# A change to a kernel

A Trainium2 kernel in Tile. Each change is traced through the code before it is run; then its result is given, and at the end why.

## The inputs

From the reference program:

~~~python
D_MODEL = 1024
BATCH = 1
SEQ = 512
DEPTH = 1
M_HEADS = 4
M_HEAD_DIM = D_MODEL // (2 * M_HEADS)
M_CHUNK = 64
CONV_W = 4
A_HEADS = 8
A_KV_GROUPS = 2
A_HPG = A_HEADS // A_KV_GROUPS
A_HEAD_DIM = D_MODEL // (2 * A_HEADS)
CMP_BLOCK = 32
CMP_STRIDE = 16
SEL_BLOCK = 64
SEL_TOP_N = 16
WINDOW = 512
Q_BLOCK = 128
FORCED_BONUS = 1e3
NUM_BUCKETS = 32
MAX_DISTANCE = 128
N_EXPERTS = 32
TOP_K = 4
D_EXPERT = D_MODEL
SWIGLU_LIMIT = 7.0
SWIGLU_ALPHA = 1.702
EXPERT_ROWS = 128
EPS = 1e-6
D_MIX = M_HEADS * M_HEAD_DIM + A_HEADS * A_HEAD_DIM
SPLIT_SIZES = (
    M_HEADS * M_HEAD_DIM,
    M_HEADS * M_HEAD_DIM,
    M_HEADS * M_HEAD_DIM,
    M_HEADS * M_HEAD_DIM,
    M_HEADS,
    M_HEADS,
    A_HEADS * A_HEAD_DIM,
    A_KV_GROUPS * A_HEAD_DIM,
    A_KV_GROUPS * A_HEAD_DIM,
    A_KV_GROUPS * A_HEAD_DIM,
    A_KV_GROUPS * A_HEAD_DIM,
    A_KV_GROUPS * A_HEAD_DIM,
    A_KV_GROUPS * A_HEAD_DIM,
    A_HEADS * 3,
)
D_IN = sum(SPLIT_SIZES)
def setup_inputs(seed: int = 0) -> dict:
    key = jax.random.key(seed)
    ks = jax.random.split(key, 24)
    nrm = lambda k, shape, s: jax.random.normal(k, shape, jnp.float32) * s
    L = DEPTH
    gate_base = jnp.concatenate([jnp.zeros((M_HEADS,), jnp.float32),
                                 jnp.linspace(3.0, 6.0, M_HEADS, dtype=jnp.float32)])
    return {
        "x": nrm(ks[0], (BATCH, SEQ, D_MODEL), 1.0),
        "c": nrm(ks[1], (BATCH, D_MODEL), 1.0),
        "w_ada": nrm(ks[2], (L, D_MODEL, 6 * D_MODEL), 0.5 * D_MODEL ** -0.5),
        "b_ada": nrm(ks[3], (L, 6 * D_MODEL), 0.02),
        "g_pre_mix": 1.0 + nrm(ks[4], (L, D_MODEL), 0.05),
        "g_post_mix": 1.0 + nrm(ks[5], (L, D_MODEL), 0.05),
        "g_pre_ffn": 1.0 + nrm(ks[6], (L, D_MODEL), 0.05),
        "g_post_ffn": 1.0 + nrm(ks[7], (L, D_MODEL), 0.05),
        "w_in": nrm(ks[8], (L, D_MODEL, D_IN), D_MODEL ** -0.5),
        "b_gates": gate_base + nrm(ks[9], (L, 2 * M_HEADS), 0.1),
        "conv_qk": nrm(ks[10], (L, CONV_W, 2 * M_HEADS * M_HEAD_DIM), CONV_W ** -0.5),
        "w_cmp_k": nrm(ks[11], (L, CMP_BLOCK, A_HEAD_DIM, A_HEAD_DIM), (CMP_BLOCK * A_HEAD_DIM) ** -0.5),
        "w_cmp_v": nrm(ks[12], (L, CMP_BLOCK, A_HEAD_DIM, A_HEAD_DIM), (CMP_BLOCK * A_HEAD_DIM) ** -0.5),
        "pos_cmp_k": nrm(ks[13], (L, CMP_BLOCK, A_HEAD_DIM), 0.1),
        "pos_cmp_v": nrm(ks[14], (L, CMP_BLOCK, A_HEAD_DIM), 0.1),
        "rel_bias": nrm(ks[15], (NUM_BUCKETS, A_HEADS), 0.5),
        "w_out": nrm(ks[16], (L, D_MIX, D_MODEL), D_MIX ** -0.5),
        "w_router": nrm(ks[17], (L, D_MODEL, N_EXPERTS), D_MODEL ** -0.5),
        "b_router": nrm(ks[18], (L, N_EXPERTS), 0.01),
        "w_up": nrm(ks[19], (L, N_EXPERTS, D_MODEL, 2 * D_EXPERT), D_MODEL ** -0.5),
        "b_up": nrm(ks[20], (L, N_EXPERTS, 2 * D_EXPERT), 0.01),
        "w_down": nrm(ks[21], (L, N_EXPERTS, D_EXPERT, D_MODEL), D_EXPERT ** -0.5),
        "b_down": nrm(ks[22], (L, N_EXPERTS, D_MODEL), 0.01),
    }
def setup_inputs(seed=0):
    import zlib
    import numpy as np
    out = dict(_drawn_inputs(seed))
    spreads = {}
    factors = {'g_post_ffn': 4.154, 'pos_cmp_k': 8.0, 'b_router': 3.367, 'b_up': 8.0, 'b_down': 8.0}
    for name, (base, spread) in spreads.items():
        noise = np.random.default_rng([zlib.crc32(name.encode()), seed]).standard_normal(out[name].shape)
        drawn = base * np.exp(spread * noise) if base else spread * noise
        out[name] = __import__('jax').numpy.asarray(drawn.astype(out[name].dtype))
    for name, factor in factors.items():
        out[name] = (out[name] * factor).astype(out[name].dtype)
    return out
~~~

## The kernel

This version passes the check below. Parts that the changes do not touch are left out, as marked.

~~~python
import math
from contextlib import ExitStack
import numpy as np
import concourse.bass as bass
import concourse.tile as tile
from concourse import mybir
F32 = mybir.dt.float32
F32R = mybir.dt.float32r
BF16 = mybir.dt.bfloat16
I32 = mybir.dt.int32
U32 = mybir.dt.uint32
AF = mybir.ActivationFunctionType
OP = mybir.AluOpType
AX = mybir.AxisListType
PSUM = bass.MemoryType.PSUM
DRAM = bass.MemoryType.DRAM
S = 512
D = 1024
NQ = 4
KT = 8
E = 32
NEG = -1e30
OOB = 1 << 14
# ... lines 24 to 35 stand in the diff
    for kd in KINDS:
        steps.append((SLOTS[kd], len(caps)))
        caps += SLOTS[kd]
    by = [*range(E0), *sorted(range(E0, E), key=lambda x: -caps[x])]
    assert len(caps) == E and KINDS.count("X") == 1 and KINDS[-1] == "S"
    return steps, [by.index(x) for x in range(E)], [caps[x] for x in by]
C_ID, C_IO, C_E, C_R, C_P0, C_J, C_KY, C_KP, C_K = 0, 128, 256, 288, 320, 321, 325, 357, 358
C_TI, C_TS, C_NM, C_VR, C_N = 0, 128, 256, 384, 385
def _const_main():
# ... lines 45 to 54 left out
    key = np.where(np.arange(32) < E0, 2.0 ** (22 - np.arange(32)), -np.arange(32))
# ... lines 56 to 73 left out
def mm3(nc, out, lh, ll, rh, rl, start, stop):
    nc.tensor.matmul(out, lhsT=lh, rhs=rh, start=start, stop=False)
    nc.tensor.matmul(out, lhsT=lh, rhs=rl, start=False, stop=False)
    nc.tensor.matmul(out, lhsT=ll, rhs=rh, start=False, stop=stop)
class K:
    def __init__(self, tc, A, dbg=None):
        self.tc, self.nc, self.A, self.dbg = tc, tc.nc, A, dbg or {}
# ... lines 81 to 90 stand in the diff
        self.last = self.nc.sync.dma_start(dst, src)
def emit(tc, A, dbg=None, stop_at=99):
    nc = tc.nc
    k = K(tc, A, dbg)
    es = ExitStack()
    cpool = es.enter_context(tc.tile_pool(name="const", bufs=1))
    dram = es.enter_context(tc.tile_pool(name="dram", bufs=1, space=DRAM))
    wpool = es.enter_context(tc.tile_pool(name="wts", bufs=5, side="right"))
    pk = ExitStack()
    kpool = pk.enter_context(tc.tile_pool(name="kw", bufs=1, side="right"))
    p1 = ExitStack()
    ps = p1.enter_context(tc.tile_pool(name="ps", bufs=2, space=PSUM))
    k.sp = p1.enter_context(tc.tile_pool(name="small", bufs=1))
    keep = p1.enter_context(tc.tile_pool(name="keep", bufs=8))
    mp = p1.enter_context(tc.tile_pool(name="mp", bufs=3))
    yp = p1.enter_context(tc.tile_pool(name="yp", bufs=9))
    pb = ExitStack()
    b2 = pb.enter_context(tc.tile_pool(name="b2", bufs=1))
    BUFS = {"r": NR, "P0": 8, "r2": 8, "hx": NX, "yt": 9, "L": 6, "P": 8}
    nb = [0]
    def t2(name, dt=F32, shape=(128, 512), tag="r"):
        nb[0] += 1
        pool = (kpool if tag in ("L", "P", "r2") else keep if tag == "P0" else yp if tag == "yt" else
                opool if tag in ("scr", "scr2", "h2", "hT2") else b2)
        return pool.tile(list(shape), dt, name=f"{name}_{nb[0]}", tag=tag, bufs=BUFS[tag])
    def pst(name, tag="z", shape=(128, 512)):
        nb[0] += 1
        return ps.tile(list(shape), F32, name=f"{name}_{nb[0]}", tag=tag)
# ... lines 119 to 124 left out
    ident = cst[:, C_ID:C_ID + 128]
# ... lines 126 to 150 left out
        pz = pst("bias", "s")
# ... lines 152 to 159 left out
        for kk in range(KT):
# ... lines 161 to 170 left out
        src = pb.rearrange("p (b j r) -> p j b r", b=4, j=4)[:, :, :, 0]
        dst = modT[:, part * 16:(part + 1) * 16].rearrange("p (j b) -> p j b", j=4)
        bias = prmT[:, R_BADA + part * 16:R_BADA + (part + 1) * 16].rearrange("p (j b) -> p j b", j=4)
        nc.vector.tensor_tensor(dst, src, bias, op=OP.add)
# ... lines 175 to 180 left out
        for _ in range(2):
# ... lines 182 to 198 left out
        nc.scalar.activation(r, t, AF.Exp, scale=-0.5)
# ... lines 200 to 219 left out
    for kk in range(KT):
        pz = pst("xT", "t")
# ... lines 222 to 227 left out
    def wchunk(name, segs, nk=KT, pools=None, after=None):
        W = sum(b - a for a, b in segs)
        res = []
        for k0 in range(0, KT, nk):
            pr_, ph_, pl_ = pools[k0 // nk] if pools else (wpool,) * 3
            raw = pr_.tile([128, nk, W], F32, name=f"{name}r{k0}", tag="w")
# ... lines 234 to 238 left out
            hi = ph_.tile([128, nk, W], F32R, name=f"{name}h{k0}", tag="w")
            lo = pl_.tile([128, nk, W], F32R, name=f"{name}l{k0}", tag="w")
# ... lines 241 to 252 left out
    for kk in range(KT):
# ... lines 254 to 262 left out
    y4 = dram.tile([S * 4, D], F32, name="y4")
# ... lines 264 to 283 left out
        pz = pst("zn", tag)
        sl = slice(q * 128, (q + 1) * 128)
        for kk in range(KT):
# ... lines 287 to 292 left out
        pz = pst("zt", "z")
        sl = slice(cb * 128, (cb + 1) * 128)
        for kk in range(KT):
# ... lines 296 to 298 left out
    def vm_of(w, half, after=None):
        res = []
# ... lines 301 to 313 left out
    nc.gpsimd.dma_start(bg, bass.AP(tensor=A["b_gates"].tensor, offset=A["b_gates"].offset, ap=[[0, 128], [1, 8]]))
# ... lines 315 to 325 left out
    nc.scalar.activation(lf, lf, AF.Exp, scale=-1.0)
# ... lines 327 to 353 left out
    def m_max():
        pu, pgr = pst("pu", "t"), pst("pgr", "t")
# ... lines 356 to 361 left out
        st = 1
# ... lines 363 to 368 left out
        cm = ur[cur]
# ... lines 370 to 416 left out
    def m_head(h):
# ... lines 418 to 442 left out
        for b in range(NQ):
# ... lines 444 to 450 left out
            dn = k.sp.tile([128, 2], F32, name=f"dn{h}{b}", tag="dn", bufs=4)
# ... lines 452 to 464 left out
        for nm, src in (("k", A["pos_cmp_k"]), ("v", A["pos_cmp_v"])):
# ... lines 466 to 474 left out
    def cmp_kv():
        wc = {}
        for nm, src in (("k", A["w_cmp_k"]), ("v", A["w_cmp_v"])):
            wc[nm] = mp.tile([128, 2, 8, 64], F32, name="wc" + nm, tag="w")
# ... lines 479 to 481 left out
        for j, nm in enumerate(("k", "v")):
# ... lines 483 to 582 left out
    def a_branch(h, g, br, tag):
# ... lines 584 to 586 left out
        for q in range(NQ):
# ... lines 588 to 592 left out
            nc.vector.tensor_tensor_reduce(out=Ls[q], in0=pS[:, :N], in1=big[h][:, 384 - 128 * q:384 - 128 * q + N],
                                           scale=-1.0, scalar=3e38, op0=OP.add, op1=OP.min,
# ... lines 595 to 612 left out
    def a_head(h):
# ... lines 614 to 616 left out
        first = True
        for br in range(2):
            for kt in range(NQ):
                for x in range(2):
                    nc.tensor.matmul(pY[:, kt * 128:512], lhsT=V[kt][:, br, g].rearrange("p a d -> p (a d)"),
                                     rhs=PT[br][TILE[kt]][x][:, cols(kt, kt, NQ)], start=first, stop=False)
                    first = False
# ... lines 624 to 635 left out
    def yw(kps):
        for kp in kps:
            raw, hi, lo = (wpool.tile([128, 2, D], dt, name=f"wo{n}{kp}", tag="w")
# ... lines 639 to 643 left out
    def ysp(kk, tag="hx"):
# ... lines 645 to 648 left out
    def y_mm(q, j, kks, tag):
        py = pst("y", tag)
        sl = slice(q * 128, (q + 1) * 128)
        sj = slice(j * 512, (j + 1) * 512)
        for kk in kks:
# ... lines 654 to 709 left out
    nc.gpsimd.dma_start(br_, bass.AP(tensor=A["b_router"].tensor, offset=A["b_router"].offset, ap=[[0, 128], [1, 32]]))
# ... lines 711 to 726 left out
    for kk in range(4):
# ... lines 728 to 735 left out
    for kk in range(4, 7):
# ... lines 737 to 742 left out
    pz = pst("crow", "z")
    for kk in range(KT):
# ... lines 745 to 762 left out
    h2d = dram.tile([S, D], F32, name="h2d")
# ... lines 764 to 766 left out
    def y_sum(q, kks):
        for j in range(2):
            y = P0[q, j]
            py = y_mm(q, j, kks, "sz"[j])
# ... lines 771 to 773 left out
    def norm(i, qs):
        s_ = k.sp.tile([128, len(qs)], F32, name=f"ss{i}{qs[0]}")
# ... lines 776 to 781 left out
    def x_mid(q):
        pl = plg[q // 2][:, q % 2 * 32:q % 2 * 32 + 32]
        for j in range(2):
            xs = xm[q][:, j * 512:(j + 1) * 512]
# ... lines 786 to 814 left out
    rt = es.enter_context(tc.tile_pool(name="rt", bufs=1, side="right"))
    w2pool = es.enter_context(tc.tile_pool(name="w2", bufs=NW - 5, side="right"))
    raws = []
    def rawtile(shape):
        p_ = w2pool if 0 < len(raws) % NW <= NW - 5 else wpool
        raws.append(p_.tile(shape, F32, name=f"raw{len(raws)}", tag="w"))
        return raws[-1]
    def up_w(src, kk, q=nc.sync):
        raw = rawtile([128, 2048])
        q.dma_start(raw, src[kk * 128:(kk + 1) * 128, :])
        return raw
    ahead = [up_w(A["w_up"][0, n // KT], n % KT) for n in range(NW - 1)]
    xg0 = rt.tile([128, D], F32, name="xg0")
# ... lines 828 to 843 left out
    def route(qs):
# ... lines 845 to 856 left out
        last = nc.vector.tensor_reduce(mb[:, sl], eoh[:, 0], op=OP.max, axis=AX.X)
        nc.vector.tensor_tensor(eoh[:, 1].rearrange("p n e j -> p (n e) j"), eoh[:, 0].rearrange("p n e j -> p (n e) j"),
                                cst[:, C_J:C_J + 4][:, None, :].to_broadcast([128, n * 32, 4]), op=OP.mult)
        nc.vector.tensor_reduce(tab[:, sl, 2], eoh[:, 1], op=OP.max, axis=AX.X)
        return last
# ... lines 862 to 869 left out
    for qs in ((0, 1), (2, 3)):
        last = route(qs)
        with tc.issue_after(last.ins):
# ... lines 873 to 875 left out
    if stop_at <= 4:
        po_.close(); p1.close(); es.close(); return
# ... lines 878 to 886 left out
                            op=OP.mult)
    nc.vector.tensor_copy(cnt, pp_[:, 128:160])
    nc.vector.tensor_tensor(g4, v8[:, :, 0:4], v8[:, :, 0:1].to_broadcast([128, NQ, 4]), op=OP.subtract)
    nc.scalar.activation(g4, g4, AF.Exp)
    nc.vector.tensor_reduce(gs4, g4, op=OP.add, axis=AX.X)
    nc.vector.reciprocal(gs4, gs4)
    nc.vector.tensor_tensor(g4, g4, gs4[:, :, None].to_broadcast([128, NQ, 4]), op=OP.mult)
# ... lines 894 to 900 stand in the diff
    sel = ep.tile([64, 2, 32], F32R, name="sel")
    for i in range(2):
        o = slice(32 * i, 32 * i + 32)
        nc.vector.tensor_copy(sel[o, 0], cst[o, C_ID + 32 * i:C_ID + 32 * i + 32])
# ... lines 905 to 911 stand in the diff
        for c, tg, src in ((0, "y", up_[:, 0:1024]), (1024, "l", up_[:, 1024:2048]), (2048, "y", dn_)):
            raw = ep.tile([64, 1024], F32, name=f"braw{c}", tag=tg)
            for r in (0, 32):
                nc.gpsimd.dma_start(raw[r:r + 32], src)
            if c == 1024:
                nc.gpsimd.tensor_scalar(raw, raw, 1.0, 1.0, op0=OP.add, op1=OP.mult)
            o = bt[0:64, c:c + 1024]
            nc.scalar.activation(o, raw, AF.Copy)
            nc.gpsimd.tensor_tensor(o[32:64], raw[32:64], o[32:64].bitcast(F32), op=OP.subtract)
    def indices(sets, tag):
        n = len(sets)
        pz = pq.tile([128, n, 4], F32, name=f"slot{tag}", tag="t")
        for i, parts in enumerate(sets):
            ohb = rt.tile([128, NQ, 128], BF16, name=f"oh{tag}{i}", tag="ohb", bufs=2)
            for pos_, vals, a, b in parts:
                nc.vector.tensor_tensor(ohb[:, :, a:b], cst[:, C_IO:C_IO + b - a][:, None, :].to_broadcast([128, NQ, b - a]),
                                        pos_[:, :, None].to_broadcast([128, NQ, b - a]), op=OP.is_equal)
                for q in range(NQ):
                    nc.tensor.matmul(pz[a:b, i, 0:3], lhsT=ohb[:, q, a:b], rhs=vals[:, q], start=(q == 0), stop=(q == 3))
        sv = rt.tile([128, n, 3], F32, name="sv" + tag, tag="sv", bufs=2)
        nc.vector.tensor_copy(sv, pz[:, :, 0:3])
        ti = rt.tile([128, n], I32, name="ti" + tag, tag="ti", bufs=3)
        di = rt.tile([128, n], I32, name="di" + tag, tag="di", bufs=3)
        nc.vector.scalar_tensor_tensor(ti, sv[:, :, 0], float(OOB), sv[:, :, 1], op0=OP.add, op1=OP.add)
        last = nc.vector.scalar_tensor_tensor(di, ti, 4.0, sv[:, :, 2], op0=OP.mult, op1=OP.add)
        return ti, di, last
    def half_w(src, c, k2):
        raw = rawtile([128, 2, 2, 512])
        for r in range(2):
            k.load(raw[:, r], src[(2 * k2 + r) * 128:(2 * k2 + r + 1) * 128, :].rearrange(
                "p (h c n) -> p h c n", h=2, c=2)[:, :, c, :])
        return raw
    def dn_w(src, c):
# ... lines 945 to 976 stand in the diff
    def mm_w(outs, xT, kk, ws, first, j=None, last=False):
        if j is not None:
            x = xT[0][:, kk, 128 * j:128 * j + 128]
            for c in range(2):
                for o, w in zip(outs, ws):
                    nc.tensor.matmul(o, lhsT=x, rhs=w[c], start=first and c == 0, stop=last and c == 1)
            return
        xh, xl = xT[0][:, kk, 0:128], xT[0][:, kk, 128:256]
        for o, (wh, wl) in zip(outs, ws):
            nc.tensor.matmul(o, lhsT=xh, rhs=wh, start=first, stop=False)
        for o, (wh, wl) in zip(outs, ws):
            nc.tensor.matmul(o, lhsT=xl, rhs=wh, start=False, stop=False)
        for o, (wh, wl) in zip(outs, ws):
            nc.tensor.matmul(o, lhsT=xh, rhs=wl, start=False, stop=False)
    def mm_b(outs, sel_, c0):
# ... lines 992 to 1024 stand in the diff
        nc.vector.scalar_tensor_tensor(l, pg_, 7.0, l, op0=OP.min, op1=OP.mult)
    def act_end(l, sg):
        nc.vector.scalar_tensor_tensor(l, sg, SG7, l, op0=OP.min, op1=OP.mult)
# ... lines 1028 to 1114 stand in the diff
        nc.gpsimd.tensor_copy(byx[:, :, 0], posm)
        nc.gpsimd.tensor_copy(byx[:, :, 1], tab[:, :, 2])
        bxT = bx[0:64, 256:768]
        key = ep.tile([128, 2, 32], F32, name="key")
        one = ep.tile([128, 2], F32, name="keycol")
        pz = ptile("byx", "t")
        for h in range(4):
# ... lines 1122 to 1128 left out
        rank = one[:, 1:2]
        nc.vector.tensor_reduce(rank, key[:, 1], op=OP.add, axis=AX.X)
        nc.vector.tensor_scalar(sel[:, 1], cst[0:64, C_R:C_R + 32], rank[0:64], None, op0=OP.is_equal)
        perm = ep.tile([64, 2, 32], F32, name="perm")
        nc.gpsimd.memset(perm, 0.0)
        for i in range(2):
            o = slice(32 * i, 32 * i + 32)
            nc.vector.tensor_copy(perm[o, i], sel[o, 1].bitcast(F32))
        for q in range(NQ):
            nc.tensor.transpose(pz[0:64, 1, q * 128:(q + 1) * 128], byx[:, q].rearrange("p a e -> p (a e)"), ident)
        nc.scalar.activation(bxT, pz[0:64, 1], AF.Copy)
        yield
        nc.tensor.matmul(pz[:, 0, 32:64], lhsT=cst[0:32, C_P0:C_P0 + 1].to_broadcast([32, 128]), rhs=perm[0:32, 0],
                         start=True, stop=True)
        xi = ep.tile([1, 64], I32, name="xi")
        nc.vector.tensor_copy(xi[:, 0:32], pz[0:1, 0, 32:64])
# ... lines 1145 to 1148 left out
        pos2 = rt.tile([128, NQ, 33], F32, name="pos2")
        tab2 = rt.tile([128, NQ, 3, 32], BF16, name="tab2")
# ... lines 1151 to 1159 left out
    def more(rank, xi):
# ... lines 1161 to 1172 left out
        pz = pq.tile([128, 512], F32, name="capr", tag="t")
# ... lines 1174 to 1183 left out
        for st in (1, 2, 4, 8, 16):
# ... lines 1185 to 1198 left out
        nc.vector.tensor_reduce(xt_[:, 3:4], xb[:, 1], op=OP.add, axis=AX.X)
        nc.vector.tensor_tensor(xt_[:, 1:2], xt_[:, 1:2], xt_[:, 3:4], op=OP.add)
        nc.vector.tensor_copy(xt_[:, 2:3], pend[:, 31:32])
        xrow = ep.tile([128, 2, XB], F32, name="xrow")
        for c in range(2):
            pz = pq.tile([128, 512], F32, name=f"xrow{c}", tag="t")
            nc.tensor.transpose(pz[:, 0:128], xt_[:, c:c + 1].to_broadcast([128, 128]), ident)
            nc.vector.tensor_copy(xrow[:, c], pz[:, 0:XB])
        nc.vector.tensor_copy(xi[:, 32:32 + XB], xrow[0:1, 0])
        nc.vector.tensor_copy(xi[:, 60:61], xt_[0:1, 2:3])
        nc.vector.tensor_scalar(xi[:, 61:62], xt_[0:1, 2:3], 1.0, None, op0=OP.min)
        selx = ep.tile([128, XB], F32, name="selx")
        k32 = ep.tile([128, 1], F32, name="k32")
        for i in range(4):
            o = slice(32 * i, 32 * i + 32)
            nc.vector.tensor_scalar(k32[o], cst[o, C_P0:C_P0 + 1], -32.0 * i, None, op0=OP.add)
        nc.vector.tensor_scalar(selx, xrow[:, 0], k32, None, op0=OP.is_equal)
        return selx, xrow
    def wsrc(e, dyn):
        if not dyn:
            return A["w_up"][0, e], A["w_down"][0, e]
        return tuple(A[n][0, bass.ds(e, 1)].rearrange("a d f -> (a d) f") for n in ("w_up", "w_down"))
    def prep(some):
        sets, own = [], []
        for i in some:
            kd, e = steps[i]
            p_, t_ = (posm, tab) if i < E0 else tb[2:]
            if len(kd) > 1:
                new = [[(p_[:, :, e + h], t_[:, :, :, e + h], sum(kd[:h]), sum(kd[:h + 1])) for h in range(len(kd))]]
            else:
                new = [[(p_[:, :, x], t_[:, :, :, e], 0, 128)] for x in ((e, 32) if kd[0] > 128 else (e,))]
            sets += new
            own += [i] * len(new)
        ti, di, last = indices(sets, f"s{some[0]}")
# ... lines 1233 to 1321 stand in the diff
                nc.tensor.transpose(pz[:, 0, b * 128:(b + 1) * 128],
                                    colp[:, 2, 4 * j + b:4 * j + b + 1].to_broadcast([128, 128]), ident)
            nc.scalar.activation(g[:, j * 512:(j + 1) * 512], pz[:, 0], AF.Copy)
        return g
    def partial(q, y, more=False):
        yv = y4[q * 512:(q + 1) * 512, :].rearrange("(p j) d -> p j d", j=4)
        yl = []
        for i in range(2):
            t = rawtile([128, 2, D])
# ... lines 1331 to 1335 left out
            yl.append(t)
        for j in range(4):
            if j == 0 and not more:
                nc.scalar.activation(y, yl[0][:, 0], AF.Copy, scale=g4[:, q, 0:1])
# ... lines 1340 to 1342 left out
    def ytile(i):
        if i % 2 == 0:
            nb[0] += 1
            yqs[:] = [ep.tile([128, 2, D], F32, name=f"yq{nb[0]}", tag=f"t{ysl[i // 2]}")]
        return yqs[0][:, i % 2]
    def finish(q, y, nm):
        ssf = ep.tile([128, 1], F32, name=f"ssf{nm}{q}", tag="ssf", bufs=2)
        scr = ep.tile([128, D], F32, name=f"scrf{nm}{q}", tag="y")
        nc.scalar.activation(scr, y, AF.Square, accum_out=ssf)
        nc.gpsimd.tensor_tensor(y, y, gp2, op=OP.mult)
        r = rstd_of(ssf, D, f"rf{nm}{q}")
        nc.vector.scalar_tensor_tensor(y, y, r, xm[q], op0=OP.mult, op1=OP.add)
        k.load(A["out"][0, q * 128:(q + 1) * 128, :], y)
    ti, di = idx[len(steps) - 1][0]
    tf = ep.tile([128, 1 + NQ], F32, name="tf")
    nc.vector.tensor_scalar(tf[:, 0:1], ti, 1.0, None, op0=OP.add)
    nc.vector.tensor_scalar(tf[:, 1:], cst[:, C_J:C_J + 4], -128.0, tf[:, 0:1], op0=OP.mult, op1=OP.add)
    oht = ep.tile([128, NQ, 128], F32R, name="oht", tag="y")
    nc.vector.tensor_tensor(oht, cst[:, C_IO:C_IO + 128][:, None, :].to_broadcast([128, NQ, 128]),
                            tf[:, 1:, None].to_broadcast([128, NQ, 128]), op=OP.is_equal)
    gl = ep.tile([128, NQ, 5], F32, name="gl")
    nc.vector.tensor_tensor(gl[:, :, 0:4], cst[:, C_J:C_J + 4][:, None, :].to_broadcast([128, NQ, 4]),
                            tab2[:, :, 2, E - 1:E].to_broadcast([128, NQ, 4]), op=OP.is_equal)
    nc.vector.tensor_tensor(gl[:, :, 0:4], gl[:, :, 0:4], g4, op=OP.mult)
    nc.vector.tensor_reduce(gl[:, :, 4], gl[:, :, 0:4], op=OP.add, axis=AX.X)
# ... lines 1368 to 1375 stand in the diff
        partial(q, yq[q])
    yh, yl_ = (ep.tile([128, D], F32R, name=f"yr{t}", tag=t) for t in ("l", "sg"))
    k.split(yh, yl_, py)
    for q in range(NQ):
        pc = ptile("comb", ("uA", "uB", "t", "uA")[q])
        for n in range(2):
            for i, w in enumerate((yh, yl_)):
# ... lines 1383 to 1386 left out
        else:
            nc.scalar.activation(yq[q], pc, AF.Copy, scale=gl[:, q, 4:5])
# ... lines 1389 to 1392 left out
    ys = etile("y")
    nc.scalar.activation(ys, py, AF.Copy)
    scatter(ys, di)
    free[:] = [0, 1, 2]
    ysl = [0, 1]
    nm_ = nc.values_load(xi[0:1, 61:62], min_val=0, max_val=1, skip_runtime_bounds_check_because=why)
    with tc.For_i(0, nm_, 1):
        nx = nc.values_load(xi[0:1, 60:61], min_val=0, max_val=XB, skip_runtime_bounds_check_because=why)
        with tc.For_i(0, nx, 1) as i:
            ev = nc.values_load(xi[0:1, bass.ds(i + 32, 1)], min_val=0, max_val=31, skip_runtime_bounds_check_because=why)
            selc = ep.tile([128, 1], F32R, name="selc")
            nc.vector.tensor_copy(selc, selx[:, bass.ds(i, 1)])
            px = ep.tile([128, NQ], F32, name="px")
            bx = ep.tile([128, 1], F32, name="bx")
            nc.vector.tensor_copy(bx, xrow[:, 1, bass.ds(i, 1)])
            nc.vector.tensor_scalar(px, posm[:, :, bass.ds(ev, 1)].rearrange("p q a -> p (q a)"), bx, None,
                                    op0=OP.subtract)
            tx = ep.tile([128, NQ, 3], BF16, name="tx")
# ... lines 1411 to 1427 stand in the diff
            finish(q, yq[q], "2")
    es.close()
_INS = ['x', 'w_ada', 'w_in', 'b_gates', 'w_cmp_k', 'w_cmp_v', 'pos_cmp_k', 'pos_cmp_v', 'rel_bias', 'w_out', 'w_router',
        'b_router', 'w_up', 'b_up', 'w_down', 'b_down']
_PRM = ['b_ada', 'g_pre_mix', 'g_post_mix', 'g_pre_ffn', 'g_post_ffn', 'c', 'conv_qk']
def _stage(inputs):
    prm = np.concatenate([np.asarray(inputs[n]).reshape(-1, 128) for n in _PRM])
    return {"cst": _const_main(), "oh": _const_bucket(), "prm": prm}
def kernel(**inputs):
# ... lines 1437 to 1441 left out
    for n, a in named:
        arrays[f"in_{n}_dram"] = a
        A[n] = nc.dram_tensor(f"in_{n}_dram", a.shape, mybir.dt.from_np(a.dtype), kind="ExternalInput").ap()
    A["out"] = nc.dram_tensor("out_0_dram", (1, S, D), F32, kind="ExternalOutput").ap()
# ... lines 1446 to 1449 left out
~~~

## The check

Each version is built for the chip and then run in the instruction-level simulator with its race detector on. The run must end, and the outputs must be finite and agree with the reference within bounds. A version can fail by a data race, a semaphore race, a deadlock, NaN or inf, wrong values, a read of memory that it has not written, or a refusal by the build. The simulator fills memory that was never written with NaN and refuses most reads of bytes that still belong to an earlier tile. Tile gives a tile its slot at its first write; tiles of one tag take their slots in the order in which the code first writes them, while other ready work may be reordered; a deadlock over slots is found when the kernel is built.

## Change 1, to the kernel above

~~~diff
--- before.py
+++ after.py
@@ -24,12 +24,12 @@
 NR = 14
 NX = 16
 NK = 4
-NW = 9
-NH = 4
-NL = 2
+NW = 8
+NS = 4
+GP = 512
 SG7 = 1.0 / (1.0 + math.exp(-1.702 * 7.0))
-SLOTS = {"S": (128,), "X": (256,), "H": (64, 64)}
-KINDS = "SSHHXHSSHSSHSSSHSSSHSSHS"
+SLOTS = {"S": (128,), "X": (192,), "H": (64, 64)}
+KINDS = "SSHSSHSSHSXSHSSHSSHSHSHS"
 E0 = 2
 def _steps():
     steps, caps = [], []
@@ -81,10 +81,13 @@
     def out_dbg(self, name, src):
         if name in self.dbg:
             self.nc.gpsimd.dma_start(self.dbg[name], src)
-    def split(self, hi, lo, src, scale=None):
+    def split(self, hi, lo, src, c=None, scale=None):
         nc = self.nc
         if scale is None:
-            return (nc.scalar.activation(hi, src, AF.Copy), nc.vector.tensor_sub(lo, src, hi.bitcast(F32)))
+            a = nc.scalar.activation(hi, src, AF.Copy)
+            if c is not None:
+                hi, src = hi[:, 0:c], src[:, 0:c]
+            return a, nc.vector.tensor_sub(lo, src, hi.bitcast(F32))
         return (nc.scalar.activation(hi, src, AF.Copy, scale=scale),
                 nc.vector.scalar_tensor_tensor(lo, src, scale, hi.bitcast(F32), op0=OP.mult, op1=OP.subtract))
     def load(self, dst, src):
@@ -894,7 +897,7 @@
     po_.close()
     p1.close()
     ep = es.enter_context(tc.tile_pool(name="ex", bufs=1))
-    wp = es.enter_context(tc.tile_pool(name="ew", bufs=4, side="right"))
+    wp = es.enter_context(tc.tile_pool(name="ew", bufs=NS, side="right"))
     pq = es.enter_context(tc.tile_pool(name="pse", bufs=1, space=PSUM))
     k.sp = ep
     bt = ep.tile([128, 3072], F32R, name="bt")
@@ -905,7 +908,6 @@
     cmb = [ep.tile([128, 2, 64], F32R, name=f"cmb{i}") for i in range(2)]
     for t in cmb:
         nc.vector.tensor_copy(t[64:128], cst[64:128, C_ID + 64:C_ID + 128][:, None, :].to_broadcast([64, 2, 64]))
-    xg = [xg0, ep.tile([128, D], F32, name="xg1")]
     scat = []
     def bias_rows():
         up_, dn_ = A["b_up"][0], A["b_down"][0]
@@ -945,32 +947,36 @@
         raw = rawtile([128, 2, 1024])
         k.load(raw, src[c * 256:(c + 1) * 256, :].rearrange("(k p) n -> p k n", p=128))
         return raw
-    def wsplit(raw):
+    def wsplit(raw, pool=True):
         nb[0] += 1
         f = raw if len(raw.shape) == 2 else raw.rearrange("p a n -> p (a n)") if len(raw.shape) == 3 else raw.rearrange(
             "p a b n -> p (a b n)")
-        hi, lo = (wp.tile([128, 2048], F32R, name=f"w{t}{nb[0]}", tag=t, bufs=n) for t, n in (("hi", NH), ("lo", NL)))
-        k.split(hi, lo, f)
+        hi, lo = (wp.tile([128, 2048], F32R, name=f"w{t}{nb[0]}", tag=t) for t in ("hi", "lo"))
+        c = 2048 - GP if pool else 2048
+        k.split(hi, lo[:, 0:c], f, c)
+        if pool:
+            nc.gpsimd.tensor_tensor(lo[:, c:], f[:, c:], hi[:, c:].bitcast(F32), op=OP.subtract)
         return [(hi[:, n * 512:(n + 1) * 512], lo[:, n * 512:(n + 1) * 512]) for n in range(4)]
-    gat = [0]
-    def gather(ti):
-        t = xg[gat[0] % 2]
-        gat[0] += 1
-        k.last = nc.gpsimd.indirect_dma_start(out=t, out_offset=None, in_=h2d,
-                                              in_offset=bass.IndirectOffsetOnAxis(ap=ti, axis=0),
+    def gather(ti, n=128):
+        k.last = nc.gpsimd.indirect_dma_start(out=xg0[0:n], out_offset=None, in_=h2d,
+                                              in_offset=bass.IndirectOffsetOnAxis(ap=ti[0:n], axis=0),
                                               bounds_check=S - 1, oob_is_err=False)
-        return t
+        return xg0[0:n]
     free = [0, 1, 2]
     def tsplit(src, nm, kd=(128,)):
         nb[0] += 1
         s_ = free.pop(0)
-        pz = pq.tile([128, 8, 128], F32, name=f"{nm}T{nb[0]}", tag="t")
+        n = sum(kd)
+        pz = pq.tile([128, 8, n], F32, name=f"{nm}T{nb[0]}", tag="t")
         for kk in range(KT):
-            nc.tensor.transpose(pz[:, kk, :], src[:, kk * 128:(kk + 1) * 128], ident)
+            nc.tensor.transpose(pz[:, kk, :], src[:, kk * 128:(kk + 1) * 128], ident[0:n, 0:n])
         t = ep.tile([128, 8, 256], F32R, name=f"{nm}t{nb[0]}", tag=f"t{s_}")
-        w = kd[0] if len(kd) > 1 else 128
-        v = t.rearrange("p k (e c s) -> p (k e) c s", c=2, s=w)
-        return t, k.split(v[:, :, 0], v[:, :, 1], pz.rearrange("p k (e s) -> p (k e) s", s=w)), s_
+        w = kd[0]
+        v = t[:, :, 0:2 * n].rearrange("p k (e c s) -> p k e c s", c=2, s=w)
+        if n == 2 * w:
+            v = t.rearrange("p k (e c s) -> p (k e) c s", c=2, s=w)
+            return t, k.split(v[:, :, 0], v[:, :, 1], pz.rearrange("p k (e s) -> p (k e) s", s=w)), s_
+        return t, k.split(v[:, :, 0, 0], v[:, :, 0, 1], pz), s_
     def ptile(nm, tag):
         nb[0] += 1
         return pq.tile([128, 2, 512], F32, name=f"{nm}{nb[0]}", tag=tag)
@@ -992,33 +998,33 @@
         for n, o in enumerate(outs):
             nc.tensor.matmul(o, lhsT=sel_.to_broadcast([64, 128]), rhs=bt[0:64, c0[n]:c0[n] + 512], start=False,
                              stop=True)
-    def mm_c(ps_, cm, c0):
-        for n, pt in enumerate(ps_):
-            nc.scalar.activation(bt[64:128, c0 + 1024 * n:c0 + 1024 * n + 1024], pt[64:128].rearrange("p a n -> p (a n)"),
-                                 AF.Copy)
-        for n, pt in enumerate(ps_):
-            for h in range(2):
-                c = c0 + 1024 * n + 512 * h
-                nc.tensor.matmul(pt[0:64, h], lhsT=cm, rhs=bt[:, c:c + 512], start=False, stop=True, skip_group_check=True)
-    def up_gen(xT, wsrc, sel_, act_, j=None, gate=(), between=iter(())):
-        pg_, pl_ = ptile("ug", "uA"), ptile("ul", "uB")
-        outs = [pg_[:, 0], pg_[:, 1], pl_[:, 0], pl_[:, 1]]
-        for kk in range(KT):
-            with ExitStack() as st:
-                for g in gate[:1] if kk < 2 else gate:
-                    st.enter_context(tc.issue_after(g.ins))
-                w = wsplit(ahead.pop(0) if ahead else up_w(wsrc, kk))
-            mm_w(outs, xT, kk, w, kk == 0, j, kk == KT - 1)
-            next(between, None)
-            if kk < KT - 1:
-                yield
-        if j is None:
-            mm_b(outs, sel_, (0, 512, 1024, 1536))
-        else:
-            mm_c((pg_, pl_), sel_, 0)
-        if j is None or j == 1:
-            free.append(xT[2])
-        yield lambda: act_(*(t.rearrange("p a n -> p (a n)") for t in (pg_, pl_)))
+    def low(pt, c0):
+        for h in range(2):
+            if c0[1] == c0[0] + 512:
+                nc.scalar.activation(bt[64:128, c0[0]:c0[0] + 1024], pt[64:128].rearrange("p a n -> p (a n)"), AF.Copy)
+                return
+            nc.scalar.activation(bt[64:128, c0[h]:c0[h] + 512], pt[64:128, h], AF.Copy)
+    def comb(pt, cm, c0):
+        for h in range(2):
+            nc.tensor.matmul(pt[0:64, h], lhsT=cm, rhs=bt[:, c0[h]:c0[h] + 512], start=False, stop=True,
+                             skip_group_check=True)
+    flat = lambda t: t.rearrange("p a n -> p (a n)")
+    later = []
+    def after_tiles(n, fn):
+        later.append([n, fn])
+    def tick(end=False):
+        for x in later:
+            x[0] -= 1
+        while True:
+            x = next((x for x in later if x[0] <= 0 or end), None)
+            if x is None:
+                break
+            if x[1]() is False:
+                if end:
+                    raise AssertionError
+                x[0] = 1
+                break
+            later.remove(x)
     def act_part(pg_, pl_, l, sg):
         nc.vector.tensor_scalar(l, pl_, 8.0, -6.0, op0=OP.min, op1=OP.max)
         nc.scalar.activation(sg, pg_, AF.Sigmoid, scale=1.702)
@@ -1028,87 +1034,123 @@
     def etile(tag):
         nb[0] += 1
         return ep.tile([128, D], F32, name=f"{tag}{nb[0]}", tag=tag)
-    def up2_gen(xTs, wsrc, sel_, res):
-        for c in range(2):
-            pu = [ptile("u2", "uA"), ptile("u2", "uB")]
-            for k2 in range(4):
-                w = wsplit(half_w(wsrc, c, k2))
-                for b in range(2):
-                    for r in range(2):
-                        mm_w([pu[b][:, 0], pu[b][:, 1]], xTs[b], 2 * k2 + r, w[2 * r:2 * r + 2],
-                             k2 == 0 and r == 0)
-                if k2 < 3:
-                    yield
+    class Up:
+        def __init__(self, xTs, kd, sel_, n):
+            self.xTs, self.kd, self.sel, self.n = xTs, kd, sel_, n
+            self.l, self.sg = etile("l"), etile("sg")
+            self.aTs = []
+        def tile(self, j, kk, w):
+            pair = len(self.kd) > 1
+            if kk == 0:
+                self.p = (ptile("ug", "uA"), ptile("ul", "uB"))
+            pg_, pl_ = self.p
+            mm_w([pg_[:, 0], pg_[:, 1], pl_[:, 0], pl_[:, 1]], self.xTs[0], kk, w, kk == 0, j if pair else None, kk == KT - 1)
+            if kk < KT - 1:
+                return
+            if not pair:
+                mm_b([pg_[:, 0], pg_[:, 1], pl_[:, 0], pl_[:, 1]], self.sel[0], (0, 512, 1024, 1536))
+                act_part(flat(pg_), flat(pl_), self.l, self.sg)
+                after_tiles(2, lambda: act_end(self.l, self.sg))
+                self.turn(4)
+            else:
+                low(pl_, (1024, 1536))
+                low(pg_, (0, 512))
+                def rest(o=slice(64 * j, 64 * j + 64)):
+                    comb(pl_, self.sel[j], (1024, 1536))
+                    comb(pg_, self.sel[j], (0, 512))
+                    act_part(flat(pg_)[0:64], flat(pl_)[0:64], self.l[o], self.sg[o])
+                after_tiles(self.n + 2, rest)
+                if j == 1:
+                    after_tiles(self.n + 3, lambda: act_end(self.l, self.sg))
+                    self.turn(self.n + 5)
+            if j == len(self.kd) - 1:
+                free.append(self.xTs[0][2])
+        def turn(self, n, b=0):
+            def f():
+                if not free:
+                    return False
+                self.aTs.append(tsplit(self.sg[0:64], "a", (64,)) if b else
+                                tsplit(self.l, "a", (128,) if self.kd[0] > 128 else self.kd))
+            after_tiles(n, f)
+    class Up2(Up):
+        def tile(self, c, k2, w):
+            if k2 == 0:
+                self.p = (ptile("u2", "uA"), ptile("u2", "uB"))
+            p = self.p
             for b in range(2):
-                mm_b([pu[b][:, 0], pu[b][:, 1]], sel_, (512 * c, 1024 + 512 * c))
-            def act_():
-                for b in range(2):
-                    sg, l = pu[b][:, 1], res[b][:, 512 * c:512 * c + 512]
-                    act_part(pu[b][:, 0], pu[b][:, 1], l, sg)
-                    act_end(l, sg)
+                for r in range(2):
+                    mm_w([p[b][:, 0], p[b][:, 1]], self.xTs[b], 2 * k2 + r, w[2 * r:2 * r + 2], k2 == 0 and r == 0,
+                         (None, 0)[b], k2 == 3 and r == 1)
+            if k2 < 3:
+                return
+            cs = (512 * c, 1024 + 512 * c)
+            mm_b([p[0][:, 0], p[0][:, 1]], self.sel[0], cs)
+            low(p[1], cs)
+            def act_(b):
+                o = slice(0, (128, 64)[b])
+                sg, l = p[b][o, 1], (self.l, self.sg)[b][o, 512 * c:512 * c + 512]
+                act_part(p[b][o, 0], p[b][o, 1], l, sg)
+                act_end(l, sg)
+            act_(0)
+            def rest():
+                comb(p[1], self.sel[1], cs)
+                act_(1)
+            after_tiles(2, rest)
             if c == 1:
-                free.extend(x[2] for x in xTs)
-            yield act_
-    def down_gen(aTs, tags, wsrc, sel_, ws, out_, j=None):
-        pys = [ptile("dn", t) for t in tags]
-        for c in range(4):
-            w = ws.pop(0) if ws else wsplit(dn_w(wsrc, c))
-            for aT, py in zip(aTs, pys):
-                for b in range(2):
-                    mm_w([py[:, 0], py[:, 1]], aT, 2 * c + b, w[2 * b:2 * b + 2], c == 0 and b == 0, j, c == 3 and b == 1)
-            if c < 3:
-                yield
-        for py in pys:
-            if j is None:
-                mm_b([py[:, 0], py[:, 1]], sel_, (2048, 2560))
-            else:
-                mm_c((py,), sel_, 2048)
-        if j is None or j == 1:
-            for aT in aTs:
-                free.append(aT[2])
-        out_([py.rearrange("p a n -> p (a n)") for py in pys])
-        yield
+                free.extend(x[2] for x in self.xTs)
+                self.turn(4)
+                self.turn(5, 1)
     def scatter(ys, di):
-        st = nc.gpsimd.indirect_dma_start(out=y4, out_offset=bass.IndirectOffsetOnAxis(ap=di, axis=0), in_=ys,
+        n = ys.shape[0]
+        st = nc.gpsimd.indirect_dma_start(out=y4, out_offset=bass.IndirectOffsetOnAxis(ap=di[0:n], axis=0), in_=ys,
                                           in_offset=None, bounds_check=S * 4 - 1, oob_is_err=False)
         for s_ in scat:
             tc.declare_no_dep(st.ins, s_.ins, reason="every expert writes rows of its own")
         scat.append(st)
     class Down:
-        def __init__(self, aTs, kd, wds, sel_, dis, tags=("dn",)):
-            self.wds, self.ws, self.ys = wds, [[] for _ in wds], None
-            self.gens = [down_gen(aTs, tags, w, s_, self.ws[j], self.out(dis, j if len(kd) > 1 else None),
-                                  j if len(kd) > 1 else None)
-                         for j, (w, s_) in enumerate(zip(wds, sel_))]
-            self.done = [0] * len(wds)
-        def out(self, dis, j):
-            def f(pys):
-                if j is None:
-                    for py, di in zip(pys, dis):
-                        ys = etile("y")
-                        nc.scalar.activation(ys, py, AF.Copy)
-                        scatter(ys, di)
-                    return
-                if j == 0:
-                    self.ys = etile("y")
-                nc.scalar.activation(self.ys[64 * j:64 * j + 64], pys[0][0:64], AF.Copy)
-                if j == 1:
-                    scatter(self.ys, dis[0])
-            return f
-        def ahead(self, j, n):
-            c = self.done[j] + len(self.ws[j])
-            for i in range(c, min(c + n, 4)):
-                self.ws[j].append(wsplit(dn_w(self.wds[j], i)))
-        def run(self, j, n):
-            for _ in range(n):
-                next(self.gens[j])
-                self.done[j] += 1
+        def __init__(self, up, kd, sel_, dis, out=None):
+            self.up, self.kd, self.sel, self.dis, self.out = up, kd, sel_, dis, out
+        def tile(self, j, c, w):
+            two, pair = self.kd[0] > 128, len(self.kd) > 1
+            if c == 0:
+                assert len(self.up.aTs) == 1 + two
+                self.p = [ptile("dn", t) for t in (("dn", "uA") if two else ("dn",))]
+            js = (None, 0) if two else (j if pair else None,)
+            for aT, py, jj in zip(self.up.aTs, self.p, js):
+                for b in range(2):
+                    mm_w([py[:, 0], py[:, 1]], aT, 2 * c + b, w[2 * b:2 * b + 2], c == 0 and b == 0, jj, c == 3 and b == 1)
+            if c < 3:
+                return
+            for b, (py, jj) in enumerate(zip(self.p, js)):
+                if jj is None:
+                    mm_b([py[:, 0], py[:, 1]], self.sel[0], (2048, 2560))
+                    if self.out:
+                        self.out(flat(py))
+                        continue
+                    ys = etile("y")
+                    nc.scalar.activation(ys, flat(py), AF.Copy)
+                    after_tiles(2, lambda ys=ys: scatter(ys, self.dis[0]))
+                else:
+                    low(py, (2048, 2560))
+                    def rest(py=py, jj=jj):
+                        comb(py, self.sel[b if two else jj], (2048, 2560))
+                        if jj == 0:
+                            self.ys = etile("sg" if two else "y")
+                        nc.scalar.activation(self.ys[64 * jj:64 * jj + 64], flat(py)[0:64], AF.Copy)
+                    after_tiles(1 if two else 2, rest)
+                    if two:
+                        after_tiles(4, lambda: scatter(self.ys[0:64], self.dis[1]))
+                    elif jj == 1:
+                        after_tiles(4, lambda: scatter(self.ys, self.dis[0]))
+            if j == len(self.kd) - 1:
+                for aT in self.up.aTs:
+                    free.append(aT[2])
     NB = 2
-    NA = 2
     XB = 16
     why = "the values are counts of the routing"
     steps, _, caps = _steps()
     XS = KINDS.index("X")
+    assert KINDS[XS + 1] == "S" and KINDS[XS - 1] == "S"
     def tables():
         bx = etile("sg")
         byx = bx[:, 0:256].rearrange("p (q a e) -> p q a e", q=NQ, a=2)
@@ -1233,89 +1275,109 @@
         for n, i in enumerate(own):
             idx.setdefault(i, []).append((ti[:, n:n + 1], di[:, n:n + 1]))
         return last
+    def tiles(i):
+        def grp(kd, c, n):
+            return [[(c, j, x) for x in range(n)] for j in range(len(kd))]
+        us, ds = [], []
+        if i < len(steps):
+            kd = steps[i][0]
+            us = grp((0, 0), "x", 4) if kd[0] > 128 else grp(kd, "u", 8)
+        if i > 0:
+            ds = grp(steps[i - 1][0], "d", 4)
+        if len(us) == 1 and len(ds) == 2:
+            us = [us[0][:4], us[0][4:]]
+        if len(us) == 2 and len(ds) == 1:
+            ds = [ds[0][:2], ds[0][2:]]
+        return [t for n in range(max(len(us), len(ds))) for g in (us, ds) for t in g[n:n + 1] for t in t]
+    plan = [(i, t) for i in range(len(steps) + 1) for t in tiles(i)]
+    ready, srcs = [], {}
+    def source(i, j):
+        if (i, j) not in srcs:
+            x = steps[i][1] + j
+            srcs[i, j] = wsrc(x, False) if i < E0 else wsrc(
+                nc.values_load(xi[0:1, x:x + 1], engines=(mybir.EngineType.SP,), min_val=0, max_val=31,
+                               skip_runtime_bounds_check_because=why), True)
+        return srcs[i, j]
+    def parts():
+        while plan and len(ready) < NS:
+            i, (c, j, x) = plan.pop(0)
+            with ExitStack() as st:
+                if i == 0:
+                    for g in gate[:1] if x < 2 else gate:
+                        st.enter_context(tc.issue_after(g.ins))
+                raw = (ahead.pop(0) if ahead else up_w(source(i, j)[0], x) if c == "u" else half_w(source(i, 0)[0], j, x)
+                       if c == "x" else dn_w(source(i - 1, j)[1], x))
+                ready.append(wsplit(raw, i > 0))
+        return ready.pop(0)
     idx, tb = {}, []
     first = prep([0])
     xT = gather(idx[0][0][0])
     after = k.last.ins
     with tc.issue_after(after):
         ahead.append(up_w(A["w_up"][0, (NW - 1) // KT], (NW - 1) % KT, nc.gpsimd))
-        nc.gpsimd.memset(xg[1], 0.0)
-    xT = tsplit(xT, "x")
+    xT = [tsplit(xT, "x")]
+    gate = (first,) + xT[0][1]
     with tc.issue_after(after):
         between = tables()
         next(between)
     prep([1])
-    prev = None
+    down = None
     with tc.issue_after(after):
         bias_rows()
     nh = 0
+    by_hand = ExitStack()
     for i, (kd, e) in enumerate(steps):
-        ws_ = []
-        for x in range(e, e + len(kd)):
-            ws_.append(wsrc(x, False) if i < E0 else wsrc(
-                nc.values_load(xi[0:1, x:x + 1], engines=(mybir.EngineType.SP,), min_val=0, max_val=31,
-                               skip_runtime_bounds_check_because=why), True))
-        wus, wds = zip(*ws_)
-        sel_ = [sel[:, int(i >= E0), x:x + 1] for x in range(e, e + len(ws_))]
+        if i == 2:
+            by_hand.enter_context(tc.manual_schedule(engines={mybir.EngineType.PE, mybir.EngineType.Activation,
+                                                              mybir.EngineType.DVE, mybir.EngineType.Pool}))
+        sel_ = [sel[:, int(i >= E0), x:x + 1] for x in range(e, e + len(kd))]
         two, pair = kd[0] > 128, len(kd) > 1
-        if pair:
+        if pair or two:
             cm = cmb[nh % 2]
             nh += 1
-            nc.gpsimd.tensor_copy(cm[0:64], sel[:, 1, e:e + 2][:, :, None].to_broadcast([64, 2, 64]))
-            sel_ = [cm[:, j] for j in range(2)]
-        xs = [gather(ti) for ti, _ in idx[i + 1]] if i + 1 < len(steps) else []
+            nc.gpsimd.tensor_copy(cm[0:64, 0:len(kd)], sel[:, 1, e:e + len(kd)][:, :, None].to_broadcast([64, len(kd), 64]))
+            sel_ = [cm[:, j] for j in range(2)] if pair else sel_ + [cm[:, 0]]
+        nx = idx[i + 1] if i + 1 < len(steps) else []
         kn = steps[i + 1][0] if i + 1 < len(steps) else ()
-        if two:
-            l = [etile("l"), etile("sg")]
-            g_ = up2_gen(xT, wus[0], sel_[0], l)
-            ups = [(g_, 4), (g_, 4)]
-        else:
-            l, sg = [etile("l")], etile("sg")
-            if pair:
-                ups = [(up_gen(xT, wus[j], sel_[j], lambda pg_, pl_, o=slice(64 * j, 64 * j + 64): act_part(
-                    pg_[0:64], pl_[0:64], l[0][o], sg[o]), j), 8) for j in range(2)]
+        nxt = []
+        if nx:
+            xg = gather(nx[0][0])
+        evs = tiles(i)
+        up = (Up2 if two else Up)(xT, kd, sel_, 1 if any(t[0] == "d" for t in evs) and len(steps[i - 1][0]) > 1 else 0)
+        def turn_x(b=0):
+            if not free:
+                return False
+            nxt.append(tsplit(xg if b == 0 else xg2[0], "x", (128,) if kn[0] > 128 and b == 0 else (64,) if b else kn))
+            if b == 0 and len(nx) > 1:
+                xg2.append(gather(nx[1][0], 64))
+        xg2 = []
+        for n, (c, j, x) in enumerate(evs):
+            w = parts()
+            if c == "d":
+                down.tile(j, x, w)
             else:
-                ups = [(up_gen(xT, wus[0], sel_[0], lambda pg_, pl_: act_part(pg_, pl_, l[0], sg),
-                               gate=((first,) + xT[1]) if i == 0 else (), between=between if i == 0 else iter(())), 8)]
-        dns = []
-        if prev is not None:
-            pd, pn = prev
-            dns = [(0, 4), (1, 4)] if pn == "H" else [(0, 4)] if pn == "X" or len(ups) == 1 else [(0, 2), (0, 2)]
-        if len(ups) < len(dns):
-            ups = [(ups[0][0], 4), (ups[0][0], 4)]
-        nxt = None
-        for n, (g_, c) in enumerate(ups):
-            fin = None
-            for _ in range(c):
-                fin = next(g_)
-            last = n == len(ups) - 1
-            if n < len(dns):
-                pd.ahead(dns[n][0], NA)
-            if last:
+                up.tile(j, x, w)
                 if i == 0:
-                    rank, xi, pos2, tab2 = tb
-                if i + 1 >= E0 and (i + 1 - E0) % NB == 0 and i + 2 < len(steps):
-                    prep(range(i + 2, min(i + 2 + NB, len(steps))))
-                if i == XS + 3:
-                    selx, xrow = more(rank, xi)
-                if xs:
-                    nxt = tsplit(xs[0], "x", kn)
-            if fin:
-                fin()
-            if last and not two:
-                act_end(l[0], sg)
-            if n < len(dns):
-                pd.run(*dns[n])
-        aTs = [tsplit(a, "a", kd) for a in l]
-        if len(xs) > 1:
-            nxt = [nxt, tsplit(xs[1], "x")]
+                    next(between, None)
+                    if x == 7:
+                        rank, xi, pos2, tab2 = tb
+                if nx and x == (5, 3)[two] and j == (len(kd) - 1 if not two else 1):
+                    after_tiles(1, turn_x)
+            if n == 2 and i + 1 >= E0 and (i + 1 - E0) % NB == 0 and i + 2 < len(steps):
+                prep(range(i + 2, min(i + 2 + NB, len(steps))))
+            if n == 3 and i == XS + 3:
+                selx, xrow = more(rank, xi)
+            tick()
+        if len(nx) > 1:
+            turn_x(1)
+        assert len(nxt) == len(nx)
+        xT = nxt
         if i + 1 < len(steps):
-            prev = (Down(aTs, kd, wds, sel_, [di for _, di in idx[i]], ("dn", "uA") if two else ("dn",)),
-                    "X" if two else "H" if pair else "S")
-        xT = nxt
+            down = Down(up, kd, sel_, [di for _, di in idx[i]])
+    by_hand.close()
+    tick(True)
     def gp2_rows():
-        g = xg[gat[0] % 2]
-        gat[0] += 1
+        g = xg0
         for j in range(2):
             pz = ptile("gp2", "t")
             for b in range(4):
@@ -1368,8 +1430,9 @@
     gp2 = gp2_rows()
     ysl = list(free)
     pys = []
-    for _ in down_gen(aTs, ("dn",), wds[0], sel_[0], [], pys.extend):
-        pass
+    down = Down(up, kd, sel_, [], pys.append)
+    for c, j, x in tiles(len(steps)):
+        down.tile(j, x, parts())
     py = pys[0]
     yq = [ytile(q) for q in range(NQ)]
     for q in range(2):
@@ -1411,17 +1474,14 @@
             nc.vector.tensor_copy(tx, tab[:, :, :, bass.ds(ev, 1)].rearrange("p q c a -> p q (c a)"))
             ti, di, _ = indices([[(px, tx, 0, 128)]], "x")
             wu, wd = wsrc(ev, True)
-            l, sg = etile("l"), etile("sg")
-            for fin in up_gen(tsplit(gather(ti), "x"), wu, selc[0:64], lambda pg_, pl_: act_part(pg_, pl_, l, sg)):
-                pass
-            fin()
-            act_end(l, sg)
-            def out_(pys):
-                ys = etile("y")
-                nc.scalar.activation(ys, pys[0], AF.Copy)
-                scatter(ys, di)
-            for _ in down_gen([tsplit(l, "a")], ("dn",), wd, selc[0:64], [], out_):
-                pass
+            up = Up([tsplit(gather(ti), "x")], (128,), [selc[0:64]], 0)
+            for kk in range(KT):
+                up.tile(0, kk, wsplit(up_w(wu, kk)))
+            tick(True)
+            down = Down(up, (128,), [selc[0:64]], [di])
+            for c in range(4):
+                down.tile(0, c, wsplit(dn_w(wd, c)))
+            tick(True)
         yq = [ytile(q) for q in range(NQ)]
         for q in range(NQ):
             partial(q, yq[q])
~~~

### Trace

1. Hunks in order.
 - Constants: NW 9→8, NH/NL replaced by NS=4, GP=512, X capacity 256→192, new KINDS.
 - `split` gains a column limit `c`.
 - `wp` has 4 slots for each of `hi` and `lo`.
 - `xg1` is dropped, so only `xg0` remains.
 - `wsplit` gives its last 512 `lo` columns to Pool. `gather` and `tsplit` take a row count.
 - `mm_c`, `up_gen`, `up2_gen` and `down_gen` become `low`, `comb`, `Up`, `Up2`, `Down` and a queue `later`/`tick`.
 - `tiles`, `plan` and `parts` order the weights. `manual_schedule` starts at i=2.
 - `gp2_rows` uses `xg0`. The tail and the overflow loop use the new classes.

2. KINDS: H stands at 2,5,8,12,15,18,20,22, X at 10, and there are 15 S, giving 24 steps. Capacities number 16+1+15=32=E. Steps 9 and 11 are S and the last is S, so the asserts hold. No H follows an H.

3. Raw slots: `0 < len(raws) % NW <= NW - 5` sends residues 1..3 to `w2pool` (3 slots) and 0,4..7 to `wpool` (5 slots), matching the pools. `ahead` holds 7 chunks plus chunk 7 of expert 0, all eight of step 0. That agrees with `plan`.

4. Do the `hi`/`lo` slots cycle? Call n of `parts` fills tiles n..n+3 and pops n, whose matmuls follow at once. Call n+1 writes n+4 into the slot of n, whose readers are already emitted. With ACT, DVE, Pool and PE in program order this points backwards. Pool's subtract reads and writes SBUF only, which is legal for it.

5. Space: `wp` grows from 6 to 8 tiles of 8 KiB (+16). The raw slots lose 8 and `xg1` loses 4, so the net is +4 KiB per partition. The total cannot be formed from the printed lines. PSUM tags t, uA, uB and dn remain 4 KiB each, 16 KiB in all.

6. S after S: events u0..u7, d0..d3. A count m fires at the tick m-1 events later. At u5 `turn_x` takes the third of the slots t0..t2. At u7 xT frees its slot, `act_end` runs at d0 and the `l` transpose at d2. d3 frees the old aT. The next `Down` finds one aT.

7. H after S: u×8, d×2, u×8, d×2, with self.n=0. `low` follows kk=7 and `rest` runs after the next d, before the second group writes `uA`/`uB`. For j=1, `rest` is at e+1, `act_end` at e+2 and `turn` at e+4, which is u1 of the next S. The next `Up` calls `etile("l")` first, but a slot is taken at first write, which is u7. The `l` read is older.

8. S with an H down: u0..3, d×4, u4..7, d×4. `rest` of j=0 runs at u4, before `dn` is rewritten. `ys` half 0 is written there, half 1 in the next step's u0, and the scatter is at u2. The next `y` write comes at that step's end.

9. X: can `turn_x(1)` after step 9 find no slot? Step 8 is H. Its aT is freed at the last d, aT(9) took xT's slot, and nxt[0] holds the third, so one is free. In step 10, x×4, d×2, x×4, d×2: both xT slots free at c=1, `turn_x` takes one, and d3 frees aT(9). At u0 and u1 of step 11 the two aT take the rest.

10. Step 11: at u5 `free` is empty, so `turn_x` returns False and is retried. At u7 xT is freed and it succeeds. The `l` turn is due at d2, fails, and succeeds at d3, where both X aT are freed before `tick`. Step 12's `Down` has its aT. X's second output uses tag `sg` at d3, after step 11's `act_end` at d0. Its `uA` is read out at d3, before step 12 writes it.

11. Shapes for 64 rows: `ident[0:64,0:64]` and `pz` [128,8,64] is 2 KiB. `t[:, :, 0:128]` holds 64 hi then 64 lo columns, and `mm_w(..., 0)` takes 0:128. Rows 64:128 are the low part, and `comb` adds them by the identity rows of `cmb`. `sel_[1]` is `cm[:,0]`, filled with len(kd)=1. This agrees.

12. `di` has 3 slots. Prep of 3,4 is at i=1, n=2. If step 2 has its own prep (left out), this tile takes step 0's slot, whose scatter is emitted at u0 of step 2. Step 2's first Pool gather needs only `ti`, whose slot is free earlier, and the `di` write lies outside the manual region and may be placed later. Later preps (B at step 3, after step 1's scatter at n=0) point backwards. No cycle shows in the printed lines.

13. The tail: `tick(True)` flushes in list order, so H22's `rest` precedes its scatter. `ysl` has two slots for four `yq` halves. `plan` ends with step 24's four d tiles. The out-of-bounds rows of a gather keep old `xg0` rows. The removed `memset` covered only `xg1`; any clearing of `xg0` lies in left-out lines.

14. `gp2_rows` now writes `xg0`, and `gp2` is read by `finish`. Does a gather come between? In the overflow loop `tsplit(gather(ti), "x")` writes `xg0`, and afterwards `finish(q, yq[q], "2")` reads `gp2`. The old code alternated two buffers, so it kept the row. With an overflow, the second finish would multiply by gathered tokens, giving wrong values. Without one, `nm_` is 0 and neither the gather nor the second finish runs.

15. Does the input overflow? 2048 assignments over 32 experts average 64. The ranked capacities are one 192, thirteen 128 and sixteen 64, plus 128 for experts 0 and 1. The spread of counts cannot be fixed from the code. The largest lists look to be near the limits, but the ranking gives the large experts the large slots.

16. Weighing: the ordering closes at every traced step. The one real fault is the `xg0`/`gp2` overlap, reached only on an overflow of the routing. The riskiest access on the ordinary path is the slot chain of step 11, which the retry in `tick` closes. The forecast is a pass, with wrong values the main alternative.

Verdict before the run: it passes the check (chance of passing: 66 in 100).

### Result

The version passed the check.

## Why change 1 passed

A near version deadlocked:

~~~text
DeadlockException: Deadlock detected!
Tile raw187_8555 (needed by I-8556, InstDMACopy from kernel.py::827) is waiting for a slot of tag 'w' of pool 'w2' (bufs=3); all of that tag's slots are held by raw179_8422, raw185_8520, raw186_8538.
Tile ug931_8429 (needed by I-8431, InstMatmult from kernel.py::988) is waiting for a slot of tag 'uA' of pool 'pse' (bufs=1); all of that tag's slots are held by dn921_8289.
Tile y927_8414 (needed by I-8415, InstActivation from kernel.py::1139) is waiting for a slot of tag 'y' of pool 'ex' (bufs=1); all of that tag's slots are held by y925_8397.
[cut]
~~~

From that version to this one:

~~~diff
--- before.py
+++ after.py
@@ -1136,5 +1136,5 @@
                         comb(py, self.sel[b if two else jj], (2048, 2560))
                         if jj == 0:
-                            self.ys = etile("y")
+                            self.ys = etile("sg" if two else "y")
                         nc.scalar.activation(self.ys[64 * jj:64 * jj + 64], flat(py)[0:64], AF.Copy)
                     after_tiles(1 if two else 2, rest)
~~~

The riskiest place is the last weight tile of the step after `X`. At `c == 3` the first output takes `etile("y")`. Its scatter is `after_tiles(2, lambda ys=ys: scatter(ys, self.dis[0]))`, so it is emitted one weight tile later. `rest` is queued with `after_tiles(1 if two else 2, rest)`, so it runs in the same `tick`, before that scatter.

In the near version `rest` also used `y`, one slot. The message shows `y927_8414` waiting for the slot held by `y925_8397`. `manual_schedule` covers Activation and Pool. The scatter comes after the next `parts()`, whose Pool subtraction needs `hi` from Activation, and that `hi` stands behind the blocked write of I-8415. That closes the circle. `ug931_8429`, waiting on `dn921_8289`, likely follows from it, since the blocked copy reads that `uA` tile.

`self.ys = etile("sg" if two else "y")` separates the two. That step's own `sg` was last read in `act_end`, emitted at its first down tile. The next `sg` write comes only after eight up tiles and a delay, while `after_tiles(4, ...)` emits this scatter at the third. The rule, slot at first write and freed after the last access, comes from the stated Tile rules and the message.

On a chip. No chip run of this version is shown, and a pass in the simulator leaves that open.

The trace in hindsight. The forecast was right. Step 10 decided it: "X's second output uses tag `sg` at d3, after step 11's `act_end` at d0" is the line that matters. The trace did not say that `y` is still held there by a scatter not yet emitted, and step 16 gave the credit to the retry in `tick` for the transposed tiles. Step 12 rested on left-out lines. The build settles its slot doubts.

Step 14's fault is in the passing version: `g = xg0` is returned as `gp2`, and the overflow `gather` overwrites it before `finish(q, yq[q], "2")`. Whether any list overflowed is not printed; the wrong result there was not run.

To carry over. When scatters are deferred under a manual schedule, check for each single-slot tag that the previous tile's last reader is emitted before the next tile's first write, counting the delays in ticks.
